# A gated attention, state-space and MLP transformer layer for 256 tokens

A Trainium2 kernel in raw Bass, and a series of changes to it. Each change is traced through the code, then its result is given.

The sync engine streams weight units from `wstream` into the four slots of `raw`; the scalar engine copies each unit into `whi`, the vector engine stores the remainder in `wlo`, and the tensor engine multiplies both against split activations into banks of `ps`. The counts `w_loaded`, `hi_ready`, `lo_ready` and `unit_done` pass a slot around this ring, with the two splitting engines three units ahead. In the `ssd` section, four groups of eight heads run in two halves: the scalar engine forms differences and exponentials in `decay[half]`, the vector engine multiplies them by `cb`, and the tensor engine consumes them and counts `y_done`. The gpsimd engine loads `a_rows`, gains and other side inputs by DMA. Order between engines, and between a write and a later read on the scalar or vector engine, comes from explicit semaphore waits.

## The inputs

The reference program's inputs, by name, type and shape:

~~~text
x: float32 [1, 256, 2048]
p: float32 [1, 1, 256, 256]
rel_bias: float32 [32, 8]
g_mix_pre: float32 [1, 2048]
w_in: float32 [1, 2048, 17440]
ssm_conv_w: float32 [1, 4, 3072]
ssm_conv_b: float32 [1, 3072]
ssm_dt_bias: float32 [1, 32]
ssm_a_log: float32 [1, 32]
ssm_d: float32 [1, 32]
ssm_norm_g: float32 [1, 2048]
sc_conv_w: float32 [1, 3, 1024]
w_br_attn: float32 [1, 1024, 2048]
w_br_ssm: float32 [1, 2048, 2048]
w_br_conv: float32 [1, 1024, 2048]
w_out: float32 [1, 2048, 2048]
g_mix_post: float32 [1, 2048]
g_mlp_pre: float32 [1, 2048]
w_mlp_up: float32 [1, 2048, 8192]
w_mlp_down: float32 [1, 8192, 2048]
g_mlp_post: float32 [1, 2048]
g_ple_pre: float32 [1, 2048]
w_ple_gate: float32 [1, 2048, 2048]
w_ple_proj: float32 [1, 256, 2048]
g_ple_post: float32 [1, 2048]
~~~

## The kernel

This version passes the check below. Parts that the changes do not touch are left out, as marked.

~~~python
from contextlib import ExitStack
import numpy as np
import concourse.bass as bass
from concourse import mybir
F32 = mybir.dt.float32
F32R = mybir.dt.float32r
ALU = mybir.AluOpType
ACT = mybir.ActivationFunctionType
AX = mybir.AxisListType
ds = bass.ds
P = 128
T = 256
D = 2048
DT = D // P
HEADS, BUCKETS = 8, 32
GROUPS, GROUP_HEADS, HEAD_DIM = 4, 8, 64
SSM_HEADS = GROUPS * GROUP_HEADS
EPS = 1e-6
MASKED = -1e30
CAUSAL = T + P
SLOTS = 4
LEAD = SLOTS - 1
BLOCK = 4
STAGES = [
# ... lines 25 to 46 left out
UNITS = _u
G_MIX_PRE, G_MLP_PRE, G_PLE_PRE, G_SSM, D_SKIP = (DT * i for i in range(5))
CONV_W = 5 * DT
CONV_B = CONV_W + 24 * 4
SC_W = CONV_B + 24
CONSTS = SC_W + 8 * 3
# ... lines 53 to 60 left out
def build(nc, wstream, x_in, x_tok_in, p_in, consts_in, heads_in, rel_in, gains_in, out):
    bias_rows = nc.dram_tensor("bias_rows", [HEADS, P, CAUSAL], F32)
    decay_rows = nc.dram_tensor("decay_rows", [SSM_HEADS, T], F32)
    at = [(nc.sbuf_base + 63) // 64 * 64]
    def place(name, shape, dt=F32, where=None):
        size = 4 * int(np.prod(shape[1:]))
        if where is None:
            where = at[0]
            at[0] += (size + 31) // 32 * 32
        return nc.alloc_sbuf_tensor_at(name, shape, dt, offset=where)
    def region(kib):
        where = at[0]
        at[0] += kib * 1024
        return where
# ... lines 75 to 145 left out
    post_parts = place("post_parts", [P, 2, 4])
    pre_parts = place("pre_parts", [P, 2, 4])
    ple_parts = place("ple_parts", [P, 2, 4])
    post_rs = place("post_rs", [P, 2])
    pre_rs = place("pre_rs", [P, 2])
    ple_rs = place("ple_rs", [P, 2])
    scrap = place("scrap", [P, 1])
    rs_col = place("rs_col", [P, 2])
    assert at[0] <= nc.sbuf_usable_end, at[0]
    ctx = ExitStack()
    with ctx:
        def sem(name):
            return ctx.enter_context(nc.semaphore(name))
        ps = ctx.enter_context(nc.psum_tensor("ps", [P, 8, 512], F32))
# ... lines 160 to 190 left out
        m_turned, m_hi, m_lo = sem("m_turned"), sem("m_hi"), sem("m_lo")
        dt_summed, bc_taps, bc_ready, cb_done, cb_masked = (
            sem("dt_summed"), sem("bc_taps"), sem("bc_ready"), sem("cb_done"), sem("cb_masked"))
        soft_dve, soft_act = sem("soft_dve"), sem("soft_act")
        a_ready, a_stored, tok_done, tok_copied = sem("a_ready"), sem("a_stored"), sem("tok_done"), sem("tok_copied")
        a_rows_loaded = [sem("a_rows_loaded0"), sem("a_rows_loaded1")]
        seg_ready = [sem("seg_ready0"), sem("seg_ready1")]
        decay_ready = [sem("decay_ready0"), sem("decay_ready1")]
        mix_ready = [sem("mix_ready0"), sem("mix_ready1")]
        xs_taps, xs_ready, xsT_done, xdt_ready = sem("xs_taps"), sem("xs_ready"), sem("xsT_done"), sem("xdt_ready")
        y_done, z_ready, y_skipped, y_gated = sem("y_done"), sem("z_ready"), sem("y_skipped"), sem("y_gated")
        group_squared, group_summed = sem("group_squared"), sem("group_summed")
        group_var, group_std_ready, group_rs = sem("group_var"), sem("group_std_ready"), sem("group_rs")
        y_normed, y_ssm_hi, y_ssm_lo = sem("y_normed"), sem("y_ssm_hi"), sem("y_ssm_lo")
        p_hi, p_split = sem("p_hi"), sem("p_split")
        up_summed, hidden_hi = sem("up_summed"), sem("hidden_hi")
        ple_gate, emb_scaled, ple_gated, ple_squared, ple_gained = (
            sem("ple_gate"), sem("emb_scaled"), sem("ple_gated"), sem("ple_squared"), sem("ple_gained"))
        ple_added, ple_var, ple_std, ple_inverse = (
            sem("ple_added"), sem("ple_var"), sem("ple_std"), sem("ple_inverse"))
        out_ready, out_stored = sem("out_ready"), sem("out_stored")
        block = ctx.enter_context(nc.Block())
        def two(tensor, i):
            return tensor[:, ds(2 * i, 2)]
        BRANCHES = 8
        NORM_AT = (10, 12, 14, 15)
        UP_COPIES = BLOCK0["gm"] - BRANCHES
        gate = ev.rearrange("p a b t -> p (a b t)").rearrange("p (k n) -> p k n", k=2)
        def m_bank(j, odd):
            return bank[4 + j % 2 * 2 + odd].rearrange("p (a t) -> p a t", a=2)
        NEXT = ("mlp", "ple")
        def turned_tile(kt):
            return bank[4 + kt // 4 % 2 * 2 + kt % 2][:, kt // 2 % 2 * T:kt // 2 % 2 * T + T]
        OUT_PARTS = ((0, 0, 1024), (0, 1024, 1024), (1, 0, 1024), (1, 1024, 512), (1, 1536, 512))
        @block.sync
        def _(sp):
            def load_x(i):
                sp.dma_start(xT[:, 4 * i:4 * i + 4, :], x_in[:, 4 * i:4 * i + 4, :]).then_inc(x_loaded[i], 16)
            def load_w(n):
                sp.dma_start(raw[:, n, :], wstream[n]).then_inc(w_loaded[n], 16)
            load_x(0)
            load_w(0)
            load_w(1)
            load_x(1)
            load_w(2)
            load_w(3)
            load_x(2)
            load_x(3)
            with sp.Fori(1, UNITS // SLOTS) as it:
                for s in range(SLOTS):
                    sp.wait_ge(lo_ready, it * SLOTS + (s + 1 - SLOTS))
                    sp.dma_start(raw[:, s, :], wstream[ds(it * SLOTS + s, 1)]
                                 .rearrange("o p n -> (o p) n")).then_inc(w_loaded[s], 16)
            for n in range(UNITS // SLOTS * SLOTS, UNITS):
                sp.wait_ge(lo_ready, n + 1 - SLOTS)
                sp.dma_start(raw[:, n % SLOTS, :], wstream[n]).then_inc(w_loaded[n % SLOTS], 16)
            for i, (k, n0, n) in enumerate(OUT_PARTS):
                sp.wait_ge(out_ready, i + 1)
                sp.dma_start(out[:, k, n0:n0 + n], x_tok[:, k, n0:n0 + n]).then_inc(out_stored, 16)
            sp.wait_ge(out_stored, 16 * len(OUT_PARTS))
        @block.scalar
        def _(act):
            def split_hi(e, c):
                s = c % SLOTS
                act.wait_ge(w_loaded[s], e * 4 + 16 * (c // SLOTS + 1))
                if c >= SLOTS or not isinstance(e, int):
                    act.wait_ge(unit_done, e + (c + 1 - SLOTS))
                act.activation(whi[:, s, :], raw[:, s, :], ACT.Copy).then_inc(hi_ready, 1)
            def step(e, c):
                if isinstance(e, int) and e + c + LEAD >= UNITS:
                    return
                split_hi(e, c + LEAD)
            def copy_right(ue, uc, be, bc_):
                g = bc_ % 2
                act.wait_ge(unit_done, ue + (uc + 1))
                if bc_ >= 2 or not isinstance(be, int):
                    act.wait_ge(block_done, be + (bc_ - 1))
                act.activation(right[:, g], pair[g][:, :, T:2 * T], ACT.Copy).then_inc(right_copied, 1)
            def split_normed(j):
                for b in (2 * j, 2 * j + 1):
                    act.wait_ge(normed, b + 1)
                    act.activation(act1[:, 2 * b:2 * b + 2, 0, :], ev[:, b % 2], ACT.Copy)\
                       .then_inc(normed_hi, 1)
            def split_x(j):
                act.wait_ge(x_loaded[j], 16)
                for kt in range(4 * j, 4 * j + 4):
                    act.activation(act0[:, kt, 0, :], xT[:, kt, :], ACT.Copy,
                                   scale=consts[:, G_MIX_PRE + kt:G_MIX_PRE + kt + 1]).then_inc(x_hi, 1)
            def square_x(j):
                for b in (2 * j, 2 * j + 1):
                    act.activation(x_sq[:, b, :], xT[:, 2 * b:2 * b + 2], ACT.Square).then_inc(x_squared, 1)
            def copy_v(b):
                act.wait_ge(unit_done, 8 * b + 8)
                if b == 0:
                    act.wait_ge(col_inverse, 1)
# ... lines 286 to 289 left out
            def sigmoid_gate(ue, uc, de, done):
                act.wait_ge(unit_done, ue + (uc + 1))
                act.wait_ge(block_done, de + done)
                act.activation(gate, pair[1], ACT.Sigmoid).then_inc(gate_ready, 1)
            act.dma_start(consts[:, 0:DT], consts_in[:, 0:DT]).then_inc(gain_loaded, 16)
            act.dma_start(rel[:, :], rel_in).then_inc(rel_loaded, 16)
            act.dma_start(consts[:, DT:CONSTS], consts_in[:, DT:CONSTS]).then_inc(consts_loaded, 16)
            act.wait_ge(made, 1)
            act.activation(scrap[:, :], ones[:, 0:1], ACT.Sqrt)
            act.wait_ge(gain_loaded, 16)
            split_x(0)
            split_hi(0, 0)
            split_hi(0, 1)
            split_x(1)
            split_hi(0, 2)
            for c in range(16):
# ... lines 306 to 310 left out
                if c == 9:
                    act.wait_ge(col_var, 1)
                    act.activation(rs_col[:, :], rs_col[:, :], ACT.Sqrt).then_inc(col_std, 1)
                    act.wait_ge(var_ready, 1)
                    act.activation(rs[:, :], rs[:, :], ACT.Sqrt).then_inc(std_ready, 1)
                if c == 10:
                    copy_v(0)
                if c in NORM_AT:
                    split_normed(NORM_AT.index(c))
            U, B = UNIT0["qk"], BLOCK0["qk"]
# ... lines 321 to 330 left out
            U, B = UNIT0["att"], BLOCK0["att"]
# ... lines 332 to 346 left out
            U, B = UNIT0["dt"], BLOCK0["dt"]
# ... lines 348 to 353 left out
            for name in ("ga", "gc"):
                U, B = UNIT0[name], BLOCK0[name]
# ... lines 356 to 364 left out
            U, B = UNIT0["xs"], BLOCK0["xs"]
            for c in range(8):
# ... lines 367 to 370 left out
                if c == 1:
                    act.wait_ge(soft_dve, 1)
                    act.activation(s_exp[:, :], s_abs[:, :], ACT.Exp).then_inc(soft_act, 1)
                    act.activation(ah[:, :], head_consts[:, 1:2], ACT.Exp).then_inc(soft_act, 1)
                    act.wait_ge(soft_dve, 2)
                    act.activation(s_log[:, :], s_one[:, :], ACT.Ln).then_inc(soft_act, 1)
                if c % 4 == 3:
                    copy_right(0, U + c, 0, B + c // 4)
            U, B = UNIT0["ssd"], BLOCK0["ssd"]
            act.wait_ge(tok_copied, 1)
            def group_std(g):
                act.wait_ge(group_var, g + 1)
                act.activation(rg[:, :], rg[:, :], ACT.Sqrt).then_inc(group_std_ready, 1)
            def segments(g, half, two, first):
                if two == 0:
                    act.wait_ge(a_rows_loaded[half], g * 16 + 16)
                    if not first:
                        act.wait_ge(y_done, g * 2)
                for i in (2 * two, 2 * two + 1):
                    h = 4 * half + i
                    act.activation(decay[half][:, i, 0:T], a_rows[:, h, :], ACT.Relu,
                                   bias=a_tok[:, 0, ds(g * 8 + h, 1)], scale=-1.0)
                    act.activation(decay[half][:, i, T:CAUSAL], a_rows[:, h, P:T], ACT.Relu,
                                   bias=a_tok[:, 1, ds(g * 8 + h, 1)], scale=-1.0).then_inc(seg_ready[half], 1)
            def decay_exp(g, half):
                act.wait_ge(seg_ready[half], g * 4 + 4)
                act.activation(decay[half][:, :, :], decay[half][:, :, :], ACT.Exp, scale=-1.0)\
                   .then_inc(decay_ready[half], 1)
            def group_hi(g):
                act.wait_ge(y_normed, g + 1)
                act.activation(act2[:, ds(g * 4, 4), 0, :], z[:, :, :], ACT.Copy).then_inc(y_ssm_hi, 1)
            def group(g, first=False, last=False):
                for c in range(16):
                    step(g * 16, U + c)
                    if c == 1 and not first:
                        group_std(g - 1)
                    if c == 4:
                        decay_exp(g, 0)
                    if c in (1, 2, 4, 5):
                        segments(g, c // 4, (c - 1) % 3, first)
                    if c == 5:
                        decay_exp(g, 1)
                    if c == 3 and not first:
                        group_hi(g - 1)
                    if c % 4 == 3 and not (last and c > 8):
                        copy_right(g * 16, U + c, g * 4, B + c // 4)
                    if c == 6:
                        act.wait_ge(xs_taps, g * 4 + 4)
# ... lines 419 to 422 left out
                    if c == 15:
                        act.wait_ge(y_gated, g + 1)
                        act.activation(group_sq[:, :, :], z[:, :, :], ACT.Square).then_inc(group_squared, 1)
            group(0, first=True)
            with act.Fori(1, GROUPS - 1) as g:
                group(g)
            group(GROUPS - 1, last=True)
            U, B = UNIT0["gm"], BLOCK0["gm"]
            def split_merged(j):
                for odd in range(2):
                    act.wait_ge(m_turned, 2 * j + odd + 1)
                    act.activation(act3[:, 4 * j + odd:4 * j + odd + 3:2, 0, :], m_bank(j, odd), ACT.Copy)\
                       .then_inc(m_hi, 1)
# ... lines 436 to 442 left out
                if c % 16 == 12:
                    split_merged(c // 16)
                if c % 16 == 0 and c:
                    sigmoid_gate(0, U + c - 1, 0, B + c // 16)
            act.wait_ge(p_loaded, 16)
            act.activation(p_act[:, :, 0, :], pT[:, :, :], ACT.Copy).then_inc(p_hi, 1)
            act.activation(scrap[:, :], ones[:, 0:1], ACT.Sqrt)
            def post_squares(k, b, src):
                if b:
                    act.wait_ge(post_squared, 8 * k + 2 * b)
                elif k:
                    act.wait_ge(pre_squared, 4)
                for t in range(2):
                    act.activation(squares[:, t, :], src[:, t, :], ACT.Square,
                                   accum_out=post_parts[:, t, b:b + 1]).then_inc(post_squared, 1)
            def pre_squares(k, j):
                act.wait_ge(x_new, 4 * k + j + 1)
# ... lines 460 to 467 left out
            def turned_split(k, j, gain):
                for kt in range(4 * j, 4 * j + 4):
# ... lines 470 to 473 left out
                    act.activation(act1[:, kt, 0, :], turned_tile(kt), ACT.Copy,
                                   scale=consts[:, gain + kt:gain + kt + 1]).then_inc(turned_hi, 1)
            def emb_copy(i):
                act.wait_ge(unit_done, UNIT0[f"emb{i}"] + 1)
                src = ps[:, 6:8, :] if i % 2 else pair[BLOCK0[NEXT[i // 2]] % 2]
                act.activation(emb[:, :, 512 * i:512 * i + 512], src, ACT.Copy).then_inc(emb_copied, 1)
            def turn(k, gain):
                act.wait_ge(post_var, k + 1)
                act.activation(post_rs[:, :], post_rs[:, :], ACT.Sqrt).then_inc(post_std, 1)
                emb_copy(2 * k)
                step(0, UNIT0[f"emb{2 * k}"])
                turned_split(k, 0, gain)
                emb_copy(2 * k + 1)
                step(0, UNIT0[f"emb{2 * k + 1}"])
            U, B = UNIT0["out"], BLOCK0["out"]
# ... lines 489 to 496 left out
            def hidden(be, b):
                act.wait_ge(block_done, be + (BLOCK0["mlp"] + b + 1))
                act.activation(act2[:, 2 * b:2 * b + 2, 0, :], ev[:, b % 2], ACT.Copy).then_inc(hidden_hi, 1)
            def quarter(e, be, first=False, last_=False):
                U, B = UNIT0["mlp"], BLOCK0["mlp"]
# ... lines 502 to 527 left out
            U, B = UNIT0["ple"], BLOCK0["ple"]
            def gated(b):
                act.wait_ge(unit_done, U + 8 * b + 8)
                if b:
                    act.wait_ge(ple_gained, b)
                for t in range(2):
                    act.activation(gate[:, t, :], pair[(B + b) % 2][:, t, :], ACT.Sigmoid,
                                   scale=pre_rs[:, t:t + 1]).then_inc(ple_gate, 1)
            def squared(b):
                if b:
                    act.wait_ge(ple_squared, 2 * b)
                else:
                    act.wait_ge(pre_squared, 8)
                for t in range(2):
                    act.wait_ge(ple_gated, 2 * b + t + 1)
                    act.activation(squares[:, t, :], rowbuf[:, t, :], ACT.Square, accum_out=ple_parts[:, t, b:b + 1])\
                       .then_inc(ple_squared, 1)
            for c in range(32):
                step(0, U + c)
# ... lines 547 to 550 left out
                if c == 8:
                    act.wait_ge(pre_var, 2)
                    act.activation(pre_rs[:, :], pre_rs[:, :], ACT.Sqrt).then_inc(pre_std, 1)
                if c == 9:
                    act.wait_ge(pre_inverse, 2)
                    gated(0)
                if c == 10:
                    squared(0)
                if c in (16, 24):
                    squared(c // 8 - 1)
                if c in (15, 23, 31):
                    gated(c // 8)
            act.activation(scrap[:, :], ones[:, 0:1], ACT.Sqrt)
            squared(3)
            act.wait_ge(ple_var, 1)
            act.activation(ple_rs[:, :], ple_rs[:, :], ACT.Sqrt).then_inc(ple_std, 1)
        @block.vector
        def _(dve):
            def split_lo(e, c):
                s = c % SLOTS
                dve.wait_ge(hi_ready, e + (c + 1))
                dve.tensor_tensor(wlo[:, s, :], raw[:, s, :], whi[:, s, :], ALU.subtract)\
                   .then_inc(lo_ready, 1)
            def step(e, c):
                if isinstance(e, int) and e + c + LEAD >= UNITS:
                    return
                split_lo(e, c + LEAD)
            def sum_to(dst, be, bc_, signal, uncopied=0):
                g = bc_ % 2
                dve.wait_ge(right_copied, be + (bc_ + 1 - uncopied))
                dve.tensor_tensor(dst, pair[g][:, :, 0:T], right[:, g], ALU.add).then_inc(signal, 1)
            def column(i):
                return consts[:, ds(i, 1)]
# ... lines 584 to 597 left out
            def rest_x(j):
                for kt in range(4 * j, 4 * j + 4):
                    dve.wait_ge(x_hi, kt + 1)
                    dve.scalar_tensor_tensor(act0[:, kt, 1, :], xT[:, kt, :],
                                             consts[:, G_MIX_PRE + kt:G_MIX_PRE + kt + 1], act0[:, kt, 0, :],
                                             ALU.mult, ALU.subtract).then_inc(x_lo, 1)
            def add_squares(first, end):
                for b in range(first, end):
                    dve.wait_ge(x_squared, b + 1)
                    if b >= 2:
                        dve.wait_ge(x_sq_added, b - 1)
                    dve.tensor_tensor(x_sq[:, 0, :], x_sq[:, 0, :], x_sq[:, b, :], ALU.add).then_inc(x_sq_added, 1)
# ... lines 610 to 642 left out
            U, B = UNIT0["qk"], BLOCK0["qk"]
# ... lines 644 to 654 left out
            U, B = UNIT0["att"], BLOCK0["att"]
# ... lines 656 to 687 left out
            U, B = UNIT0["dt"], BLOCK0["dt"]
# ... lines 689 to 755 left out
            for i, (name, side) in enumerate((("ga", sc_step), ("gc", bc_step))):
                U, B = UNIT0[name], BLOCK0[name]
# ... lines 758 to 763 left out
            U, B = UNIT0["xs"], BLOCK0["xs"]
            for c in range(8):
# ... lines 766 to 769 left out
                if c == 1:
# ... lines 771 to 774 left out
                    dve.wait_ge(soft_dve, 3)
                    dve.tensor_scalar(s_a[:, :], s_dif[:, :], 0.0, None, ALU.is_equal).then_inc(soft_dve, 1)
                    dve.wait_ge(soft_dve, 4)
                    dve.tensor_tensor(s_dif[:, :], s_dif[:, :], s_a[:, :], ALU.add).then_inc(soft_dve, 1)
                    dve.wait_ge(soft_act, 3)
                    dve.tensor_tensor(s_log[:, :], s_log[:, :], s_a[:, :], ALU.add).then_inc(soft_dve, 1)
                    dve.wait_ge(soft_dve, 6)
                    dve.reciprocal(s_dif[:, :], s_dif[:, :]).then_inc(soft_dve, 1)
                    dve.tensor_tensor(s_log[:, :], s_log[:, :], s_exp[:, :], ALU.mult).then_inc(soft_dve, 1)
                    dve.wait_ge(soft_dve, 8)
# ... lines 785 to 798 left out
                        dve.wait_ge(cb_done, g + 1)
                        dve.tensor_tensor(cb[:, g, :], bank[4 + g][:, 0:CAUSAL], mask[:, :], ALU.mult)\
                           .then_inc(cb_masked, 1)
                if c == 6:
                    dve.wait_ge(tok_done, 1)
                    dve.tensor_copy(dt_tok[:, :, :], bank[4][:, 0:64].rearrange("p (k h) -> p k h", k=2))
                    dve.tensor_copy(a_tok[:, :, :], bank[4][:, 64:128].rearrange("p (k h) -> p k h", k=2))\
                       .then_inc(tok_copied, 1)
                if c % 4 == 3:
                    sum_to(ev[:, c // 4], 0, B + c // 4, block_done, BRANCHES)
            U, B = UNIT0["ssd"], BLOCK0["ssd"]
            dve.wait_ge(tok_copied, 1)
            def mix(g, half):
                dve.wait_ge(decay_ready[half], g + 1)
                dve.tensor_tensor(decay[half][:, :, :], decay[half][:, :, :],
                                  cb[:, ds(g, 1), :].to_broadcast([P, 4, CAUSAL]), ALU.mult)\
                   .then_inc(mix_ready[half], 1)
            def taps(g, k):
                for t in range(4):
                    conv4(lambda a, b: ev[:, t // 2, t % 2, a:b], lambda a, b: xs[:, t, a:b],
                          g * 4 + t, k, xs_taps if t == 3 else None)
            def group_variance(g):
                dve.wait_ge(group_summed, g + 1)
                dve.tensor_scalar(rg[:, :], bank[4][:, 0:T], 1.0 / 512, EPS, ALU.mult, ALU.add)\
                   .then_inc(group_var, 1)
            def group_norm(g):
                dve.wait_ge(group_std_ready, g + 1)
                dve.reciprocal(rg[:, :], rg[:, :]).then_inc(group_rs, 1)
                dve.wait_ge(group_rs, g + 1)
                for t in range(4):
                    ins = dve.scalar_tensor_tensor(z[:, t, :], z[:, t, :], column(g * 4 + (G_SSM + t)),
                                                   rg[:, :], ALU.mult, ALU.mult)
                ins.then_inc(y_normed, 1)
            def group_lo(g):
                dve.wait_ge(y_ssm_hi, g + 1)
                dve.tensor_tensor(act2[:, ds(g * 4, 4), 1, :], z[:, :, :], act2[:, ds(g * 4, 4), 0, :],
                                  ALU.subtract).then_inc(y_ssm_lo, 1)
            def group(g, first=False, last=False):
                for c in range(16):
# ... lines 838 to 857 left out
                        dve.wait_ge(xs_taps, g * 4 + 2)
                        taps(g, 1)
                    if c == 5:
                        dve.wait_ge(xs_taps, g * 4 + 3)
                        taps(g, 0)
                    if c in (6, 8):
                        mix(g, c // 8)
                    if c == 7:
                        dve.wait_ge(lo_ready, g * 16 + (U + c + 1 + LEAD))
                        sum_to(z[:, 2:4, :], g * 4, B + 1, block_done, BRANCHES)
                    if c == 9:
                        dve.wait_ge(xsT_done, g + 1)
                        for k in range(2):
                            ins = dve.tensor_tensor(
                                xdt[:, k, :].rearrange("p (h d) -> p h d", d=HEAD_DIM),
                                bank[4 + k].rearrange("p (h d) -> p h d", d=HEAD_DIM),
                                dt_tok[:, k, ds(g * 8, 8)].unsqueeze(2).to_broadcast([P, 8, HEAD_DIM]),
                                ALU.mult)
                        ins.then_inc(xdt_ready, 1)
                    if c in (11, 15) and not last:
                        sum_to(ev[:, c // 4 - 2], g * 4, B + c // 4, block_done, BRANCHES)
                    if c == 14:
                        dve.wait_ge(y_done, g * 2 + 2)
                        for t in range(4):
                            ins = dve.scalar_tensor_tensor(
                                xs[:, t, :], xs[:, t, :], column(g * 4 + (D_SKIP + t)),
                                bank[6 + t // 2][:, t % 2 * T:t % 2 * T + T], ALU.mult, ALU.add)
                        ins.then_inc(y_skipped, 1)
                        dve.wait_ge(y_skipped, g + 1)
                        dve.wait_ge(z_ready, g + 1)
# ... lines 888 to 892 left out
            U, B = UNIT0["gm"], BLOCK0["gm"]
            def merged_rest(j):
                for odd in range(2):
                    dve.wait_ge(m_hi, 2 * j + odd + 1)
                    dst = act3[:, 4 * j + odd:4 * j + odd + 3:2]
                    dve.tensor_tensor(dst[:, :, 1, :], m_bank(j, odd), dst[:, :, 0, :], ALU.subtract)\
                       .then_inc(m_lo, 1)
# ... lines 900 to 914 left out
            def post_sums(k):
                dve.wait_ge(post_squared, 8 * k + 8)
                dve.tensor_reduce(post_rs[:, :], post_parts[:, :, :], AX.X, ALU.add).then_inc(post_added, 1)
                dve.wait_ge(post_added, k + 1)
                dve.tensor_scalar(post_rs[:, :], post_rs[:, :], 1.0 / D, EPS, ALU.mult, ALU.add)\
                   .then_inc(post_var, 1)
# ... lines 921 to 941 left out
            def turn(k, gain):
                post_root(k)
                new_x(k, 0)
                step(0, UNIT0[f"emb{2 * k}"])
                turned_rest(k, 0, gain)
                new_x(k, 1)
                step(0, UNIT0[f"emb{2 * k + 1}"])
            def turn_on(k, c, gain):
                if c == 0:
                    turned_rest(k, 1, gain)
                    new_x(k, 2)
                if c == 1:
                    new_x(k, 3)
                if c in (2, 4):
                    turned_rest(k, c // 2 + 1, gain)
            def pre_chain(k):
                dve.wait_ge(pre_squared, 4 * k + 4)
                dve.tensor_reduce(pre_rs[:, :], pre_parts[:, :, :], AX.X, ALU.add).then_inc(pre_added, 1)
                dve.wait_ge(pre_added, k + 1)
                dve.tensor_scalar(pre_rs[:, :], pre_rs[:, :], 1.0 / D, EPS, ALU.mult, ALU.add).then_inc(pre_var, 1)
            U, B = UNIT0["out"], BLOCK0["out"]
# ... lines 963 to 999 left out
            def post_gain(b, dst):
                n = slice(512 * b, 512 * b + 512)
                dve.wait_ge(block_done, BLOCK0["ple"] - 3 + b)
                dve.tensor_tensor(dst, y[:, :, n], gain_mlp[:, n].unsqueeze(1).to_broadcast([P, 2, 512]), ALU.mult)\
                   .then_inc(post_gained, 1)
            def quarter(e, be, qe, first=False, last_=False):
                U = UNIT0["mlp"]
# ... lines 1007 to 1040 left out
            U, B = UNIT0["ple"], BLOCK0["ple"]
            def gated(b):
                n = slice(512 * b, 512 * b + 512)
                for t in range(2):
                    dve.wait_ge(ple_gate, 2 * b + t + 1)
                    if b:
                        dve.wait_ge(ple_squared, 2 * b)
                    dve.tensor_tensor(rowbuf[:, t, :], gate[:, t, :], emb[:, t, n], ALU.mult).then_inc(ple_gated, 1)
                dve.wait_ge(emb_scaled, b + 1)
                dve.tensor_tensor(emb_gain[:, :, n], gate, emb_gain[:, :, n], ALU.mult).then_inc(ple_gained, 1)
            dve.wait_ge(emb_copied, 4)
            for c in range(32):
# ... lines 1053 to 1055 left out
                    pre_chain(1)
                if c == 8:
                    dve.wait_ge(pre_std, 1)
                    dve.reciprocal(pre_rs[:, :], pre_rs[:, :]).then_inc(pre_inverse, 1)
                if c == 9:
                    gated(0)
                if c in (15, 23, 31):
                    gated(c // 8)
            dve.wait_ge(ple_squared, 8)
            dve.tensor_reduce(ple_rs[:, :], ple_parts[:, :, :], AX.X, ALU.add).then_inc(ple_added, 1)
            dve.wait_ge(ple_added, 1)
            dve.tensor_scalar(ple_rs[:, :], ple_rs[:, :], 1.0 / D, EPS, ALU.mult, ALU.add).then_inc(ple_var, 1)
            dve.wait_ge(ple_std, 1)
            dve.reciprocal(ple_rs[:, :], ple_rs[:, :]).then_inc(ple_inverse, 1)
            dve.wait_ge(ple_inverse, 1)
            dve.wait_ge(ple_gained, 4)
            for k, n0, n in OUT_PARTS:
                at_ = slice(n0, n0 + n)
                dve.scalar_tensor_tensor(x_tok[:, k, at_], emb_gain[:, k, at_], ple_rs[:, k:k + 1],
                                         x_tok[:, k, at_], ALU.mult, ALU.add).then_inc(out_ready, 1)
        @block.gpsimd
        def _(pool):
            pool.memset(ones[:, :], 1.0).then_inc(made, 1)
            pool.memset(ident[:, :], 0.0).then_inc(ident_made, 1)
            pool.wait_ge(ident_made, 1)
            pool.affine_select(out=ident[:, :], in_=ident[:, :], compare_op=ALU.not_equal, fill=1.0, base=0,
# ... lines 1082 to 1087 left out
            for b in range(BUCKETS):
                first, end = T - starts[b + 1], T - starts[b]
                ins = pool.tensor_copy(bias_row[:, first:end], rel[:, b:b + 1].to_broadcast([HEADS, end - first]))
            ins.then_inc(bias_filled, 1)
            pool.wait_ge(bias_filled, 1)
            pool.wait_ge(unit_done, 8)
            pool.dma_start(bias_rows.ap()[:, 0, :], bias_row[:, :]).then_inc(bias_stored, 16)
            for i in range(7):
                n = 1 << i
                pool.wait_ge(bias_stored, 16 * (i + 1))
                pool.wait_ge(unit_done, 8 + 3 * (i + 1))
                pool.dma_start(bias_rows.ap()[:, n:2 * n, :], bias_rows.ap()[:, 0:n, :]).then_inc(bias_stored, 16)
            pool.wait_ge(bias_stored, 16 * 8)
            for h in range(HEADS):
                pool.wait_ge(unit_done, 32 + h)
                shifted = bass.AP(tensor=bias_rows.ap().tensor, offset=h * P * CAUSAL + P - 1,
                                  ap=[[CAUSAL - 1, P], [1, T]])
# ... lines 1105 to 1114 left out
            for i in range(4):
                pool.wait_ge(normed, 8)
                pool.wait_ge(unit_done, UNIT0["ga"] + 8 * i)
                n = slice(1024 * (i % 2), 1024 * (i % 2) + 1024)
                pool.dma_start(x_tok[:, i // 2, n], x_tok_in[:, i // 2, n]).then_inc(x_tok_loaded, 16)
            pool.wait_ge(block_done, BLOCK0["xs"])
            pool.memset(mask[:, :], 1.0).then_inc(mask_made, 1)
# ... lines 1122 to 1130 left out
            def load_rows(first, half):
                pool.dma_start(a_rows[:, 4 * half:4 * half + 4, :],
                               rows[ds(first + 4 * half, 4), :].partition_broadcast(P))\
                    .then_inc(a_rows_loaded[half], 16)
            load_rows(0, 0)
            load_rows(0, 1)
            with pool.Fori(0, GROUPS - 1) as g:
                for half in range(2):
                    pool.wait_ge(seg_ready[half], g * 4 + 4)
                    load_rows(g * 8 + 8, half)
            pool.wait_ge(unit_done, UNIT0["out"])
            pool.dma_start(gain_mix[:, :], gains_in[0].partition_broadcast(P)).then_inc(mix_gain_loaded, 16)
            for i, (tile, after) in enumerate(((gain_mlp, 16), (gain_ple, 24))):
                pool.wait_ge(unit_done, UNIT0["mlp"] + after)
                pool.dma_start(tile[:, :], gains_in[i + 1].partition_broadcast(P)).then_inc(gains_loaded, 16)
            pool.wait_ge(gains_loaded, 32)
            for b in range(4):
                n = slice(512 * b, 512 * b + 512)
                pool.wait_ge(unit_done, UNIT0["mlp"] + 40 if b < 2 else UNIT0["ple"] + 10)
                pool.wait_ge(emb_copied, b + 1)
                for k in range(2):
                    i = pool.tensor_tensor(emb_gain[:, k, n], emb[:, k, n], gain_ple[:, n], ALU.mult)
                i.then_inc(emb_scaled, 1)
        @block.tensor
        def _(pe):
            def products(e, c, act_of, kts, be, bc_, first, last, tiles=2, place=None, split=None):
                s, g = c % SLOTS, bc_ % 2
                place = place or (lambda i, t: i * 256 + t * P)
                if first and (bc_ >= 2 or not isinstance(be, int)):
                    pe.wait_ge(block_done, be + (bc_ - 1))
                for i, kt in enumerate(kts):
                    if split is not None:
                        pe.wait_ge(turned_lo, split + kt + 1)
                    a = act_of(kt)
                    for t in range(tiles):
                        at_ = place(i, t)
                        pe.matmul(bank[2 * g + t], whi[:, s, at_:at_ + P], a.rearrange("p a t -> p (a t)"),
                                  start=first and i == 0, stop=False)
                    for t in range(tiles):
                        at_ = place(i, t)
                        mm = pe.matmul(bank[2 * g + t][:, T:2 * T], wlo[:, s, at_:at_ + P], a[:, 0, :],
                                       start=False, stop=last and i == len(kts) - 1)
                return mm
            def rows_unit(e, c, acts, kt, into, first, last, split=None, raw_x=False):
                s = c % SLOTS
                pe.wait_ge(lo_ready, e + (c + 1))
                for i in range(2):
                    if split is not None:
                        pe.wait_ge(turned_lo, split + kt + i + 1)
                    if raw_x:
                        pe.wait_ge(x_lo, kt + i + 1)
                    for t in range(2):
                        out_ = into[:, t, :]
                        hi = acts[:, kt + i, 0, t * P:t * P + P]
                        lo = acts[:, kt + i, 1, t * P:t * P + P]
                        n = slice(512 * i, 512 * i + 512)
                        pe.matmul(out_, hi, whi[:, s, n], start=first and i == 0, stop=False)
                        pe.matmul(out_, hi, wlo[:, s, n], start=False, stop=False)
                        mm = pe.matmul(out_, lo, whi[:, s, n], start=False, stop=last and i == 1)
                mm.then_inc(unit_done, 1)
            def rows_block(e, c, acts, be, bc_):
                pe.wait_ge(block_done, be + (bc_ - 1))
                for j in range(8):
                    rows_unit(e, c + j, acts, 2 * j, pair[bc_ % 2], j == 0, j == 7)
            def unit(e, c, act_of, j, be, bc_, n=BLOCK, split=None):
                pe.wait_ge(lo_ready, e + (c + 1))
                products(e, c, act_of, range(4 * j, 4 * j + 4), be, bc_, j == 0, j == n - 1, split=split)\
                    .then_inc(unit_done, 1)
            def of(tensor):
                return lambda kt: tensor[:, kt]
# ... lines 1201 to 1212 left out
            U, B = UNIT0["qk"], BLOCK0["qk"]
# ... lines 1214 to 1222 left out
            U, B = UNIT0["att"], BLOCK0["att"]
# ... lines 1224 to 1244 left out
            U, B = UNIT0["dt"], BLOCK0["dt"]
# ... lines 1246 to 1249 left out
            def gate_block(e, c, ge, gates):
                if gates or not isinstance(ge, int):
                    pe.wait_ge(gate_ready, ge + gates)
                for j in range(8):
                    rows_unit(e, c + j, act1, 2 * j, pair[1], j == 0, j == 7)
            pe.wait_ge(block_done, BLOCK0["dt"])
            for i, (name, acts) in enumerate((("ga", y_att), ("gc", y_sc))):
                U, B = UNIT0[name], BLOCK0[name]
                def gated_branch(it):
                    gate_block(it * 12, U, it, 4 * i)
                    pe.wait_ge(block_done, it + B)
                    for j in range(4):
                        rows_unit(it * 12, U + 8 + j, acts, 2 * j, pair[0], j == 0, j == 3)
# ... lines 1263 to 1266 left out
            U, B = UNIT0["xs"], BLOCK0["xs"]
# ... lines 1268 to 1283 left out
            U, B = UNIT0["ssd"], BLOCK0["ssd"]
            pe.wait_ge(tok_copied, 1)
            def sum_group(g):
                pe.wait_ge(group_squared, g + 1)
                for t in range(4):
                    mm = pe.matmul(bank[4][:, 0:T], ones[:, :], group_sq[:, t, :], start=t == 0, stop=t == 3)
                mm.then_inc(group_summed, 1)
# ... lines 1291 to 1334 left out
            U, B = UNIT0["gm"], BLOCK0["gm"]
# ... lines 1336 to 1350 left out
            U, B = UNIT0["out"], BLOCK0["out"]
# ... lines 1352 to 1373 left out
            def turn(k):
                B = BLOCK0[NEXT[k]]
                if k == 0:
                    pe.wait_ge(p_split, 1)
                    pe.wait_ge(post_squared, 6)
                pe.wait_ge(block_done, B - 1)
                rows_unit(0, UNIT0[f"emb{2 * k}"], p_act, 0, pair[B % 2], True, True)
                rows_unit(0, UNIT0[f"emb{2 * k + 1}"], p_act, 0, ps[:, 6:8, :], True, True)
                turn_chunk(k, 0)
                pe.wait_ge(emb_copied, 2 * k + 1)
                if k == 0:
                    pe.wait_ge(post_squared, 8)
            def turn_on(k, c):
                if c in (0, 2, 4):
                    turn_chunk(k, c // 2 + 1)
            turn(0)
            U, B = UNIT0["mlp"], BLOCK0["mlp"]
            def ups(e, c, be, bc_, n):
                for i in range(n):
                    for j in range(4):
                        unit(e, c + 4 * i + j, of(act1), j, be, bc_ + i)
            def downs(e, be):
                for i in range(4):
                    rows_block(e, U + 32 + 8 * i, act2, be, B + 8 + i)
# ... lines 1398 to 1403 left out
            with pe.Fori(1, 4) as q:
                with pe.Fori(0, 4) as it:
                    ups(q * 64 + it * 8, U, q * 12 + it * 2, B, 2)
                downs(q * 64, q * 12)
            turn(1)
            U, B = UNIT0["ple"], BLOCK0["ple"]
            for c in range(32):
                if c in (0, 8):
                    pe.wait_ge(block_done, B + c // 8 - 1)
                if c in (16, 24):
                    pe.wait_ge(ple_gate, 2 * (c // 8) - 2)
                rows_unit(0, U + c, act1, 2 * (c % 8), pair[(B + c // 8) % 2], c % 8 == 0, c % 8 == 7,
                          split=16 if c < 8 else None)
                turn_on(1, c)
def _blocks(w, c0, c1):
    k = w.shape[0]
    a = w[:, c0:c1].reshape(k // 512, 4, P, (c1 - c0) // 256, 256)
    return a.transpose(3, 0, 2, 1, 4).reshape((c1 - c0) // 256, k // 512, P, 1024)
def _rows(w):
    k, n = w.shape
    return w.reshape(k // 256, 2, P, n // 512, 512).transpose(3, 0, 2, 1, 4).reshape(-1, P, 1024)
def _in_turns(blocks):
    first = blocks[:2].transpose(1, 0, 2, 3)
    return np.concatenate([first.reshape(-1, P, 1024), blocks[2:].reshape(-1, P, 1024)])
def _tiles(v):
    return v.reshape(-1, P).T
def kernel(**inputs):
# ... lines 1431 to 1434 left out
    Q, K, V, Z, XBC, DTC, SB, SC, SH, G = 0, 1024, 2048, 3072, 5120, 8192, 8224, 9248, 10272, 11296
    parts = []
    def put(units):
        parts.append(units.reshape(-1, P, 1024))
# ... lines 1439 to 1479 left out
    def feature_major(x):
        return x.T.reshape(-1, P, T).transpose(1, 0, 2)
# ... lines 1482 to 1493 left out
    args = [nc.dram_tensor(k, v.shape, mybir.dt.from_np(v.dtype), kind="ExternalInput").ap()
            for k, v in arrays.items()]
    out = nc.dram_tensor("out", (P, 2, D), F32, kind="ExternalOutput").ap()
# ... lines 1497 to 1501 left out
~~~

## The check

Each version is built for the chip and then run in the instruction-level simulator with its race detector on. The run must end, and the outputs must be finite and agree with the reference within bounds. A version can fail by a data race (a PSUM bank conflict among them), a semaphore race, a deadlock, NaN or inf, wrong values, a read of memory that it has not written, or a refusal by the build. The simulator fills memory that was never written with NaN and refuses most reads of bytes that still belong to an earlier tile.

## Change 1, to the kernel above

This one passes the check and is taken as given; some later changes start from it.

~~~diff
--- before.py
+++ after.py
@@ -381,11 +381,9 @@
             def group_std(g):
                 act.wait_ge(group_var, g + 1)
                 act.activation(rg[:, :], rg[:, :], ACT.Sqrt).then_inc(group_std_ready, 1)
-            def segments(g, half, two, first):
+            def segments(g, half, two):
                 if two == 0:
                     act.wait_ge(a_rows_loaded[half], g * 16 + 16)
-                    if not first:
-                        act.wait_ge(y_done, g * 2)
                 for i in (2 * two, 2 * two + 1):
                     h = 4 * half + i
                     act.activation(decay[half][:, i, 0:T], a_rows[:, h, :], ACT.Relu,
@@ -404,12 +402,18 @@
                     step(g * 16, U + c)
                     if c == 1 and not first:
                         group_std(g - 1)
-                    if c == 4:
-                        decay_exp(g, 0)
-                    if c in (1, 2, 4, 5):
-                        segments(g, c // 4, (c - 1) % 3, first)
-                    if c == 5:
-                        decay_exp(g, 1)
+                    if first and c in (1, 3):
+                        segments(g, 0, c // 2)
+                    if c in (0, 2):
+                        if c == 0 and not first:
+                            act.wait_ge(y_done, g * 2)
+                        segments(g, 1, c // 2)
+                    if c in (4, 5):
+                        decay_exp(g, c - 4)
+                    if c in (13, 14) and not last:
+                        if c == 13:
+                            act.wait_ge(y_done, g * 2 + 1)
+                        segments(g + 1, 0, c - 13)
                     if c == 3 and not first:
                         group_hi(g - 1)
                     if c % 4 == 3 and not (last and c > 8):
~~~

## Change 2, to the kernel above

~~~diff
--- before.py
+++ after.py
@@ -206,6 +206,7 @@
         up_summed, hidden_hi = sem("up_summed"), sem("hidden_hi")
         ple_gate, emb_scaled, ple_gated, ple_squared, ple_gained = (
             sem("ple_gate"), sem("emb_scaled"), sem("ple_gated"), sem("ple_squared"), sem("ple_gained"))
+        tile_done = sem("tile_done")
         ple_added, ple_var, ple_std, ple_inverse = (
             sem("ple_added"), sem("ple_var"), sem("ple_std"), sem("ple_inverse"))
         out_ready, out_stored = sem("out_ready"), sem("out_stored")
@@ -558,12 +559,23 @@
                     squared(0)
                 if c in (16, 24):
                     squared(c // 8 - 1)
-                if c in (15, 23, 31):
+                if c in (15, 23):
                     gated(c // 8)
-            act.activation(scrap[:, :], ones[:, 0:1], ACT.Sqrt)
-            squared(3)
-            act.wait_ge(ple_var, 1)
-            act.activation(ple_rs[:, :], ple_rs[:, :], ACT.Sqrt).then_inc(ple_std, 1)
+            act.wait_ge(ple_gained, 3)
+            for t in range(2):
+                if t == 0:
+                    act.wait_ge(tile_done, 1)
+                else:
+                    act.activation(scrap[:, :], ones[:, 0:1], ACT.Sigmoid)
+                    act.wait_ge(unit_done, U + 32)
+                act.activation(gate[:, t, :], pair[(B + 3) % 2][:, t, :], ACT.Sigmoid,
+                               scale=pre_rs[:, t:t + 1]).then_inc(ple_gate, 1)
+                act.activation(scrap[:, :], ones[:, 0:1], ACT.Sqrt)
+                act.wait_ge(ple_gated, 7 + t)
+                act.activation(squares[:, t, :], rowbuf[:, t, :], ACT.Square, accum_out=ple_parts[:, t, 3:4])\
+                   .then_inc(ple_squared, 1)
+                act.wait_ge(ple_var, t + 1)
+                act.activation(ple_rs[:, t:t + 1], ple_rs[:, t:t + 1], ACT.Sqrt).then_inc(ple_std, 1)
         @block.vector
         def _(dve):
             def split_lo(e, c):
@@ -1059,20 +1071,30 @@
                     dve.reciprocal(pre_rs[:, :], pre_rs[:, :]).then_inc(pre_inverse, 1)
                 if c == 9:
                     gated(0)
-                if c in (15, 23, 31):
+                if c in (15, 23):
                     gated(c // 8)
-            dve.wait_ge(ple_squared, 8)
-            dve.tensor_reduce(ple_rs[:, :], ple_parts[:, :, :], AX.X, ALU.add).then_inc(ple_added, 1)
-            dve.wait_ge(ple_added, 1)
-            dve.tensor_scalar(ple_rs[:, :], ple_rs[:, :], 1.0 / D, EPS, ALU.mult, ALU.add).then_inc(ple_var, 1)
-            dve.wait_ge(ple_std, 1)
-            dve.reciprocal(ple_rs[:, :], ple_rs[:, :]).then_inc(ple_inverse, 1)
-            dve.wait_ge(ple_inverse, 1)
-            dve.wait_ge(ple_gained, 4)
-            for k, n0, n in OUT_PARTS:
-                at_ = slice(n0, n0 + n)
-                dve.scalar_tensor_tensor(x_tok[:, k, at_], emb_gain[:, k, at_], ple_rs[:, k:k + 1],
-                                         x_tok[:, k, at_], ALU.mult, ALU.add).then_inc(out_ready, 1)
+            n = slice(1536, 2048)
+            dve.wait_ge(ple_squared, 6)
+            dve.wait_ge(emb_scaled, 4)
+            for t in range(2):
+                dve.wait_ge(ple_gate, 7 + t)
+                dve.tensor_tensor(rowbuf[:, t, :], gate[:, t, :], emb[:, t, n], ALU.mult).then_inc(ple_gated, 1)
+                dve.tensor_tensor(emb_gain[:, t, n], gate[:, t, :], emb_gain[:, t, n], ALU.mult)\
+                   .then_inc(ple_gained, 1)
+                dve.wait_ge(ple_squared, 7 + t)
+                dve.tensor_reduce(ple_rs[:, t:t + 1], ple_parts[:, t, :], AX.X, ALU.add).then_inc(ple_added, 1)
+                dve.wait_ge(ple_added, t + 1)
+                dve.tensor_scalar(ple_rs[:, t:t + 1], ple_rs[:, t:t + 1], 1.0 / D, EPS, ALU.mult, ALU.add)\
+                   .then_inc(ple_var, 1)
+                dve.wait_ge(ple_std, t + 1)
+                dve.reciprocal(ple_rs[:, t:t + 1], ple_rs[:, t:t + 1]).then_inc(ple_inverse, 1)
+                dve.wait_ge(ple_inverse, t + 1)
+                dve.wait_ge(ple_gained, 4 + t)
+                for k, n0, w in OUT_PARTS:
+                    if k == t:
+                        at_ = slice(n0, n0 + w)
+                        dve.scalar_tensor_tensor(x_tok[:, k, at_], emb_gain[:, k, at_], ple_rs[:, k:k + 1],
+                                                 x_tok[:, k, at_], ALU.mult, ALU.add).then_inc(out_ready, 1)
         @block.gpsimd
         def _(pool):
             pool.memset(ones[:, :], 1.0).then_inc(made, 1)
@@ -1171,7 +1193,7 @@
                         mm = pe.matmul(bank[2 * g + t][:, T:2 * T], wlo[:, s, at_:at_ + P], a[:, 0, :],
                                        start=False, stop=last and i == len(kts) - 1)
                 return mm
-            def rows_unit(e, c, acts, kt, into, first, last, split=None, raw_x=False):
+            def rows_unit(e, c, acts, kt, into, first, last, split=None, raw_x=False, tiles=(0, 1)):
                 s = c % SLOTS
                 pe.wait_ge(lo_ready, e + (c + 1))
                 for i in range(2):
@@ -1179,7 +1201,7 @@
                         pe.wait_ge(turned_lo, split + kt + i + 1)
                     if raw_x:
                         pe.wait_ge(x_lo, kt + i + 1)
-                    for t in range(2):
+                    for t in tiles:
                         out_ = into[:, t, :]
                         hi = acts[:, kt + i, 0, t * P:t * P + P]
                         lo = acts[:, kt + i, 1, t * P:t * P + P]
@@ -1187,7 +1209,10 @@
                         pe.matmul(out_, hi, whi[:, s, n], start=first and i == 0, stop=False)
                         pe.matmul(out_, hi, wlo[:, s, n], start=False, stop=False)
                         mm = pe.matmul(out_, lo, whi[:, s, n], start=False, stop=last and i == 1)
-                mm.then_inc(unit_done, 1)
+                if 1 in tiles:
+                    mm.then_inc(unit_done, 1)
+                elif last:
+                    mm.then_inc(tile_done, 1)
             def rows_block(e, c, acts, be, bc_):
                 pe.wait_ge(block_done, be + (bc_ - 1))
                 for j in range(8):
@@ -1407,7 +1432,7 @@
                 downs(q * 64, q * 12)
             turn(1)
             U, B = UNIT0["ple"], BLOCK0["ple"]
-            for c in range(32):
+            for c in range(28):
                 if c in (0, 8):
                     pe.wait_ge(block_done, B + c // 8 - 1)
                 if c in (16, 24):
@@ -1415,6 +1440,9 @@
                 rows_unit(0, U + c, act1, 2 * (c % 8), pair[(B + c // 8) % 2], c % 8 == 0, c % 8 == 7,
                           split=16 if c < 8 else None)
                 turn_on(1, c)
+            for t in range(2):
+                for c in range(28, 32):
+                    rows_unit(0, U + c, act1, 2 * (c % 8), pair[(B + 3) % 2], False, c == 31, tiles=(t,))
 def _blocks(w, c0, c1):
     k = w.shape[0]
     a = w[:, c0:c1].reshape(k // 512, 4, P, (c1 - c0) // 256, 256)
~~~

The change runs the last four `ple` units one token tile at a time, signals tile 0 by `tile_done`, and splits the closing gate, norm and output per tile. Two things are to be checked: whether `whi` and `wlo` keep all four units through both passes, with tile 0's sum complete at `tile_done`, and whether the thresholds on `ple_gate`, `ple_gated`, `ple_gained` and `ple_squared` match their per-tile increments.

Units `U + 28` to `U + 31` fall into four different slots. The pass with `tiles=(0,)` raises no `unit_done`, so no slot is released before the second pass. `tile_done` sits on tile 0's last matmul at c = 31, and matmuls complete in program order. The first place holds.

Three calls of `gated` and `squared` leave `ple_gate`, `ple_gated` and `ple_squared` at 6 and `ple_gained` at 3. The per-tile increments then give 7 and 8, and 4 and 5, which are the counts `7 + t` and `4 + t` ask for. The second place holds.

The scalar engine also writes `scrap`. In trip t = 1 it issues the Sigmoid into `scrap[:, :]`, waits for `unit_done` at `U + 32`, writes `gate`, and issues the Sqrt into `scrap[:, :]`. `unit_done` comes from the tensor engine and says nothing of the Sigmoid; the last wait tied to scalar work, `ple_var` at 1, precedes it. The two writes race. By the Trainium skill's "PSUM — Partial Sum Buffer" the ScalarE queue is strict FIFO, and no printed line reads `scrap`, so the fault shows as a broken ordering rule and not as a wrong value.

Verdict: it fails with a data race.

Result: the version failed with a data race.

~~~text
RaceCondition: Single-core race (core 0)
WRITE(scrap_120) without proper synchronization with prior op WRITE(scrap_120) which is Activation instruction #1043, but this WRITE is only synchronized with Activation instructions through #1041.
Prior Instruction I-2639 : ACT Activation out=[dt.float32@scrap_120_set:[[1, 128], [1, 1]]] in=[dt.float32@ones_111_set:[[128, 128], [1, 1]], 0, 1, 0] func=ActivationFunctionType.Sigmoid 
Current Instruction I-2642 : ACT Activation out=[dt.float32@scrap_120_set:[[1, 128], [1, 1]]] in=[dt.float32@ones_111_set:[[128, 128], [1, 1]], 0, 1, 0] func=ActivationFunctionType.Sqrt 
~~~

## Change 3, to the kernel above

~~~diff
--- before.py
+++ after.py
@@ -802,7 +802,8 @@
                 if c == 6:
                     dve.wait_ge(tok_done, 1)
                     dve.tensor_copy(dt_tok[:, :, :], bank[4][:, 0:64].rearrange("p (k h) -> p k h", k=2))
-                    dve.tensor_copy(a_tok[:, :, :], bank[4][:, 64:128].rearrange("p (k h) -> p k h", k=2))\
+                    dve.tensor_scalar(a_tok[:, :, :], bank[4][:, 64:128].rearrange("p (k h) -> p k h", k=2), -1.0,
+                                      None, ALU.mult)\
                        .then_inc(tok_copied, 1)
                 if c % 4 == 3:
                     sum_to(ev[:, c // 4], 0, B + c // 4, block_done, BRANCHES)
~~~

The change stores `a_tok` from `bank[4]` multiplied by -1.0 with a `tensor_scalar`, where a `tensor_copy` stored it unchanged. Two things are to be checked: whether the `bias` and `scale` in `segments` form the required difference of `a_rows` and `a_tok` with the sign now stored, and whether `tok_copied` still covers the writes of both `dt_tok` and `a_tok`.

The Trainium skill's "ScalarE: Activation LUTs" gives an activation as `func(scale * in + bias)`. In `segments` the input is `a_rows`, `scale=-1.0`, and the bias is a column of `a_tok`. With `a_tok` stored unchanged the Relu takes `a_tok` minus `a_rows`, and `decay_exp` with its own `scale=-1.0` turns the distance into a decay; equal values give distance 0 and decay 1.

The bias is now the negated value, so the Relu takes minus `a_rows` minus `a_tok`, a sum. Take `a_rows` = -3 and `a_tok` = -1: the distance should be 2 and becomes 4, so exp(-4) replaces exp(-2). Two values of -3 should give decay 1 and give exp(-6). Positive values clamp to 0 and always give decay 1. The diff changes no sign in `segments` or `decay_exp`.

`dt_tok` is written first and `a_tok` second on the strict FIFO vector queue, with `tok_copied` on the second, so both writes stay covered. The order holds, but `mix` carries wrong decays for all 32 heads into the output.

Verdict: it gives wrong values.

Result: the version gave wrong values.

~~~text
output 0 (1, 256, 2048): relative error 2.116e-01 (under 2e-2 is asked for); farthest at (0, 222, 1066): -7.266766548156738 for -3.6768765449523926
~~~

## Change 4, to the kernel above

~~~diff
--- before.py
+++ after.py
@@ -809,9 +809,9 @@
             U, B = UNIT0["ssd"], BLOCK0["ssd"]
             dve.wait_ge(tok_copied, 1)
             def mix(g, half):
-                dve.wait_ge(decay_ready[half], g + 1)
-                dve.tensor_tensor(decay[half][:, :, :], decay[half][:, :, :],
-                                  cb[:, ds(g, 1), :].to_broadcast([P, 4, CAUSAL]), ALU.mult)\
+                dve.wait_ge(decay_ready[half], g * 4 + 4)
+                dve.scalar_tensor_tensor(decay[half][:, :, :], decay[half][:, :, :], 1.0,
+                                         cb[:, ds(g, 1), :].to_broadcast([P, 4, CAUSAL]), ALU.min, ALU.mult)\
                    .then_inc(mix_ready[half], 1)
             def taps(g, k):
                 for t in range(4):
@@ -1136,7 +1136,7 @@
             load_rows(0, 1)
             with pool.Fori(0, GROUPS - 1) as g:
                 for half in range(2):
-                    pool.wait_ge(seg_ready[half], g * 4 + 4)
+                    pool.wait_ge(decay_ready[half], g * 4 + 4)
                     load_rows(g * 8 + 8, half)
             pool.wait_ge(unit_done, UNIT0["out"])
             pool.dma_start(gain_mix[:, :], gains_in[0].partition_broadcast(P)).then_inc(mix_gain_loaded, 16)
~~~

The change makes `mix` clamp the decay at 1.0 while multiplying by `cb`, has it wait for `decay_ready[half]` at `g * 4 + 4`, and moves the wait before `load_rows` from `seg_ready` to `decay_ready`. Two things are to be checked: whether the minimum with 1.0 leaves the values of `decay[half]` right, and whether `decay_exp` increments `decay_ready[half]` often enough to reach both thresholds.

`decay_exp` applies Exp with `scale=-1.0` to Relu results, which are never negative, so the decay does not exceed 1. The minimum with 1.0 leaves it as it is, and the multiplication by `cb` follows as before. The first place holds.

`seg_ready[half]` rises four times a group, once for each `i`, which fits `g * 4 + 4`. `decay_exp` is one instruction a half and raises `decay_ready[half]` once. In group 0 the count reaches 1, while `mix(0, 0)` at c = 6 asks for 4.

The vector engine stops there. Its next `step`, at c = 7, would split unit `U + 10`, so `lo_ready` stays at `U + 10`. The tensor engine needs `U + 11` for that unit and stops with `unit_done` at `U + 10`. The scalar engine's `step` at c = 11 needs `unit_done` at `U + 11`, so it never reaches group 1, where the second count would come from. The gpsimd engine also waits for 4 before `load_rows(8, 0)`, which group 1's `segments` needs. The circle is closed.

Verdict: it deadlocks.

Result: the version deadlocked.

~~~text
DeadlockException: Deadlock detected!
simulate(): machine quiescent with 42 timeline(s) still parked — deadlock:
  core 0 I-11233: parked on SemWait { wait: SyncWait { sync_type: semaphore, id: 105, ant_name: Some("lo_ready"), wait_mode: sem_ge_reg, wait_value: None, wait_reg: Some("SP_tmp_140") }, receive_overhead_ns: 0 }
  core 0 I-11346: parked on SemWait { wait: SyncWait { sync_type: semaphore, id: 194, ant_name: Some("decay_ready0"), wait_mode: sem_ge_reg, wait_value: None, wait_reg: Some("Pool_tmp_5359") }, receive_overhead_ns: 8 }
  core 0 I-3519: parked on SemWait { wait: SyncWait { sync_type: semaphore, id: 194, ant_name: Some("decay_ready0"), wait_mode: sem_ge_imm, wait_value: Some(4), wait_reg: None }, receive_overhead_ns: 7 }
[cut]
~~~

## Change 5, on top of change 1

~~~diff
--- before.py
+++ after.py
@@ -1165,14 +1165,13 @@
                 for i, kt in enumerate(kts):
                     if split is not None:
                         pe.wait_ge(turned_lo, split + kt + 1)
-                    a = act_of(kt)
                     for t in range(tiles):
                         at_ = place(i, t)
-                        pe.matmul(bank[2 * g + t], whi[:, s, at_:at_ + P], a.rearrange("p a t -> p (a t)"),
+                        out_ = bank[2 * g + t]
+                        a = act_of(kt)
+                        pe.matmul(out_, whi[:, s, at_:at_ + P], a.rearrange("p a t -> p (a t)"),
                                   start=first and i == 0, stop=False)
-                    for t in range(tiles):
-                        at_ = place(i, t)
-                        mm = pe.matmul(bank[2 * g + t][:, T:2 * T], wlo[:, s, at_:at_ + P], a[:, 0, :],
+                        mm = pe.matmul(out_[:, T:2 * T], wlo[:, s, at_:at_ + P], a[:, 0, :],
                                        start=False, stop=last and i == len(kts) - 1)
                 return mm
             def rows_unit(e, c, acts, kt, into, first, last, split=None, raw_x=False):
~~~

The change reorders `products` so that each tile's `whi` matmul is followed directly by its `wlo` matmul, and calls `act_of` once per tile. Two things are to be checked: whether the `start` matmul of one tile leaves the other tile's sums and written-bits in its bank intact, and whether the returned `mm` is still the last matmul of the unit, so that `unit_done` covers both tiles.

With `tiles=2`, tile `t` writes `bank[2 * g + t]`, so the tiles use banks 2g and 2g + 1. A `whi` matmul streams 2 × 256 = 512 columns, a whole 2 KiB bank; the `wlo` matmul adds into columns 256 to 511 with `start=False`. The Trainium skill's "PSUM — Partial Sum Buffer" says a first matmul clears written-bits only in the bank holding its output. Tile 1's `start` therefore clears bank 2g + 1 and leaves tile 0's sums and bits in bank 2g alone. Within each bank, `whi` still precedes `wlo` for every `kt`, so every addition comes in the old order. `of` returns `tensor[:, kt]`, the same view on each call, behind the same `turned_lo` wait.

`mm` is reassigned at each `wlo` matmul, and its final value comes from the last `kt` and t = 1. That is also the last matmul issued in the unit. Matmuls complete in program order, so `unit_done` on `mm` covers all `whi` and `wlo` reads and both tiles' writes before the slot is reused.

Verdict: it passes the check.

Result: the version passed the check.

## Change 6, to the kernel above

This one passes the check and is taken as given; a later change starts from it.

~~~diff
--- before.py
+++ after.py
@@ -194,8 +194,7 @@
         soft_dve, soft_act = sem("soft_dve"), sem("soft_act")
         a_ready, a_stored, tok_done, tok_copied = sem("a_ready"), sem("a_stored"), sem("tok_done"), sem("tok_copied")
         a_rows_loaded = [sem("a_rows_loaded0"), sem("a_rows_loaded1")]
-        seg_ready = [sem("seg_ready0"), sem("seg_ready1")]
-        decay_ready = [sem("decay_ready0"), sem("decay_ready1")]
+        seg_ready, decay_ready = sem("seg_ready"), sem("decay_ready")
         mix_ready = [sem("mix_ready0"), sem("mix_ready1")]
         xs_taps, xs_ready, xsT_done, xdt_ready = sem("xs_taps"), sem("xs_ready"), sem("xsT_done"), sem("xdt_ready")
         y_done, z_ready, y_skipped, y_gated = sem("y_done"), sem("z_ready"), sem("y_skipped"), sem("y_gated")
@@ -404,12 +403,11 @@
                     step(g * 16, U + c)
                     if c == 1 and not first:
                         group_std(g - 1)
-                    if c == 4:
-                        decay_exp(g, 0)
-                    if c in (1, 2, 4, 5):
-                        segments(g, c // 4, (c - 1) % 3, first)
-                    if c == 5:
-                        decay_exp(g, 1)
+                    if c in (7, 9):
+                        half = c // 9
+                        act.wait_ge(seg_ready, g * 2 + (half + 1))
+                        act.activation(decay[half][:, :, :], decay[half][:, :, :], ACT.Exp)\
+                           .then_inc(decay_ready, 1)
                     if c == 3 and not first:
                         group_hi(g - 1)
                     if c % 4 == 3 and not (last and c > 8):
@@ -808,8 +806,17 @@
                     sum_to(ev[:, c // 4], 0, B + c // 4, block_done, BRANCHES)
             U, B = UNIT0["ssd"], BLOCK0["ssd"]
             dve.wait_ge(tok_copied, 1)
+            def segments(g, half):
+                dve.wait_ge(a_rows_loaded[half], g * 16 + 16)
+                for i in range(4):
+                    h = 4 * half + i
+                    dve.tensor_scalar(decay[half][:, i, 0:T], a_rows[:, h, :], a_tok[:, 0, ds(g * 8 + h, 1)],
+                                      0.0, ALU.subtract, ALU.min)
+                    ins = dve.tensor_scalar(decay[half][:, i, T:CAUSAL], a_rows[:, h, P:T],
+                                            a_tok[:, 1, ds(g * 8 + h, 1)], 0.0, ALU.subtract, ALU.min)
+                ins.then_inc(seg_ready, 1)
             def mix(g, half):
-                dve.wait_ge(decay_ready[half], g + 1)
+                dve.wait_ge(decay_ready, g * 2 + (half + 1))
                 dve.tensor_tensor(decay[half][:, :, :], decay[half][:, :, :],
                                   cb[:, ds(g, 1), :].to_broadcast([P, 4, CAUSAL]), ALU.mult)\
                    .then_inc(mix_ready[half], 1)
@@ -861,7 +868,7 @@
                         dve.wait_ge(xs_taps, g * 4 + 3)
                         taps(g, 0)
                     if c in (6, 8):
-                        mix(g, c // 8)
+                        segments(g, c // 8)
                     if c == 7:
                         dve.wait_ge(lo_ready, g * 16 + (U + c + 1 + LEAD))
                         sum_to(z[:, 2:4, :], g * 4, B + 1, block_done, BRANCHES)
@@ -874,6 +881,8 @@
                                 dt_tok[:, k, ds(g * 8, 8)].unsqueeze(2).to_broadcast([P, 8, HEAD_DIM]),
                                 ALU.mult)
                         ins.then_inc(xdt_ready, 1)
+                    if c in (10, 11):
+                        mix(g, c - 10)
                     if c in (11, 15) and not last:
                         sum_to(ev[:, c // 4 - 2], g * 4, B + c // 4, block_done, BRANCHES)
                     if c == 14:
@@ -1136,7 +1145,7 @@
             load_rows(0, 1)
             with pool.Fori(0, GROUPS - 1) as g:
                 for half in range(2):
-                    pool.wait_ge(seg_ready[half], g * 4 + 4)
+                    pool.wait_ge(seg_ready, g * 2 + (half + 1))
                     load_rows(g * 8 + 8, half)
             pool.wait_ge(unit_done, UNIT0["out"])
             pool.dma_start(gain_mix[:, :], gains_in[0].partition_broadcast(P)).then_inc(mix_gain_loaded, 16)
@@ -1161,14 +1170,13 @@
                 for i, kt in enumerate(kts):
                     if split is not None:
                         pe.wait_ge(turned_lo, split + kt + 1)
-                    a = act_of(kt)
                     for t in range(tiles):
                         at_ = place(i, t)
-                        pe.matmul(bank[2 * g + t], whi[:, s, at_:at_ + P], a.rearrange("p a t -> p (a t)"),
+                        out_ = bank[2 * g + t]
+                        a = act_of(kt)
+                        pe.matmul(out_, whi[:, s, at_:at_ + P], a.rearrange("p a t -> p (a t)"),
                                   start=first and i == 0, stop=False)
-                    for t in range(tiles):
-                        at_ = place(i, t)
-                        mm = pe.matmul(bank[2 * g + t][:, T:2 * T], wlo[:, s, at_:at_ + P], a[:, 0, :],
+                        mm = pe.matmul(out_[:, T:2 * T], wlo[:, s, at_:at_ + P], a[:, 0, :],
                                        start=False, stop=last and i == len(kts) - 1)
                 return mm
             def rows_unit(e, c, acts, kt, into, first, last, split=None, raw_x=False):
~~~

## Change 7, on top of change 6

~~~diff
--- before.py
+++ after.py
@@ -376,7 +376,6 @@
                 if c % 4 == 3:
                     copy_right(0, U + c, 0, B + c // 4)
             U, B = UNIT0["ssd"], BLOCK0["ssd"]
-            act.wait_ge(tok_copied, 1)
             def group_std(g):
                 act.wait_ge(group_var, g + 1)
                 act.activation(rg[:, :], rg[:, :], ACT.Sqrt).then_inc(group_std_ready, 1)
~~~

The change removes the scalar engine's wait on `tok_copied` at the start of the `ssd` section. Two things are to be checked: whether every scalar-engine access in that section that depends on `dt_tok`, `a_tok` or the copied `bank[4]` is ordered by another semaphore, and whether the scalar engine's exponentials on `decay[half]` are ordered after the vector engine's `segments` through `seg_ready`.

`a_tok` is read by the vector engine's `segments`, and `dt_tok` by the product into `xdt`. Both stand behind `dve.wait_ge(tok_copied, 1)`. The scalar engine's own `segments` still names `a_tok`, but in the version it starts from `group` no longer calls it. In group 0, step 0 only splits a weight unit from `raw` into `whi`. Step 1 waits for `unit_done` at `U + 1`, and the tensor engine's `ssd` section opens with `pe.wait_ge(tok_copied, 1)`, so from there the scalar engine is behind the copies out of `bank[4]`. The work at c = 6 also waits for `xs_taps` at 4, raised in `taps` behind the vector engine's wait. `tok_copied` is raised once, so later groups inherit this order.

The exponentials at c = 7 and c = 9 wait for `seg_ready` at 2g + 1 and 2g + 2. The vector engine raises it on the last write of each half, and those writes follow its own `tok_copied` wait. No scalar-engine access needs the removed line.

Verdict: it passes the check.

Result: the version passed the check.

## Change 8, on top of change 1

~~~diff
--- before.py
+++ after.py
@@ -377,7 +377,6 @@
                 if c % 4 == 3:
                     copy_right(0, U + c, 0, B + c // 4)
             U, B = UNIT0["ssd"], BLOCK0["ssd"]
-            act.wait_ge(tok_copied, 1)
             def group_std(g):
                 act.wait_ge(group_var, g + 1)
                 act.activation(rg[:, :], rg[:, :], ACT.Sqrt).then_inc(group_std_ready, 1)
~~~

The change removes the scalar engine's wait on `tok_copied` before its `ssd` section, where `segments` runs from step 0. Two things are to be checked: whether the remaining waits, in `step` and on `a_rows_loaded[half]`, order the reads of `a_tok` in `segments` after the vector engine writes it, and whether the section's other scalar-engine work keeps its order with the copies out of `bank[4]`.

In group 0 the scalar engine runs `step(g * 16, U + c)` at c = 0 and then `segments(g, 1, c // 2)`, whose first activation takes column 4 of `a_tok` as bias. The step splits unit `U + 3` and waits for `unit_done` at `U + 3 + 1 - 4` = `U`. Unit `U - 1`, the eighth of `xs`, needs `lo_ready` at `U`; with a lead of 3, the vector engine makes that low part in its `xs` step c = 4. It writes `a_tok` later, at `if c == 6:`. The other wait, `a_rows_loaded[1]` at 16, counts the DMA that fills `a_rows`. Neither wait covers the write of `a_tok`, so the read and that write race.

The rest of the section is ordered. Step 1 waits for `unit_done` at `U + 1`, and the tensor engine opens its `ssd` section with `pe.wait_ge(tok_copied, 1)`. The vector engine keeps its own wait too, so later use of `bank[4]` follows the copies. Only the `segments` call at c = 0 is exposed, and it can take a bias that has not been written.

Verdict: it fails with a data race.

Result: the version failed with a data race.

~~~text
RaceCondition: Single-core race (core 0)
READ(a_tok_85) without proper synchronization with prior op WRITE(a_tok_85) which is DVE instruction #469, but this READ is only synchronized with DVE instructions through #465.
Prior Instruction I-3481 : DVE TensorCopy out=[dt.float32@a_tok_85_set:[[64, 128], [1, 64]]] in=[dt.float32@ps_set+2112:[[4096, 128], [1, 64]]]  update:S[tok_copied]++1
Current Instruction I-728 : ACT Activation wait:S[a_rows_loaded1]>=16 out=[dt.float32@decay1_79_set:[[1536, 128], [1, 256]]] in=[dt.float32@a_rows_75_set+1024:[[2048, 128], [1, 256]], dt.float32@a_tok_85_set+4:[[64, 128], [1, 1]], -1, 0] func=ActivationFunctionType.Relu 
~~~
